# A change to a kernel

A Trainium2 kernel in Tile. Each change is traced through the code before it is run; then its result is given, and at the end why.

## The inputs

From the reference program:

~~~python
D_MODEL = 1024
BATCH = 1
SEQ = 256
DEPTH = 2
CTX_LEN = 256
GRID_W = 64
RMS_EPS = 1e-6
HEAD_DIM = 64
N_Q_HEADS = 8
N_KV_HEADS = 2
Q_PER_KV = N_Q_HEADS // N_KV_HEADS
ATTN_W = N_Q_HEADS * HEAD_DIM
KV_W = N_KV_HEADS * HEAD_DIM
Q_BLOCK = 128
ROPE_THETA = 10000.0
HYENA_W = 256
HYENA_ORDER = 2
HYENA_BANDS = 16
HYENA_POS_DIM = 1 + 2 * HYENA_BANDS
HYENA_HIDDEN = 64
HYENA_INNER = 2
HYENA_FILTER_OUT = HYENA_ORDER * 2 * HYENA_W
HYENA_DECAY_TARGET = 1e-2
HYENA_FAST_PCT = 0.3
HYENA_SLOW_PCT = 1.5
HYENA_MIN_DECAY = -math.log(HYENA_DECAY_TARGET) / HYENA_SLOW_PCT
HYENA_MAX_DECAY = -math.log(HYENA_DECAY_TARGET) / HYENA_FAST_PCT
POOL_W = 256
POOL_WINDOWS = (2, 4, 8, 16)
POOL_GROUP_W = POOL_W // len(POOL_WINDOWS)
GMLP_W = 256
GMLP_CHUNK = 128
GMLP_GROUPS = 4
GMLP_GROUP_W = GMLP_W // GMLP_GROUPS
N_BRANCH = 4
FFN_HIDDEN = ((8 * D_MODEL // 3 + 255) // 256) * 256
Q_OFF = 0
K_OFF = Q_OFF + ATTN_W
V_OFF = K_OFF + KV_W
HY_OFF = V_OFF + KV_W
~~~

The reference program's inputs, by name, type and shape:

~~~text
x: float32 [1, 256, 1024]
c: float32 [1, 1024]
ctx: float32 [1, 256, 1024]
c_ctx: float32 [1024]
w_mod: float32 [2, 1024, 6144]
b_mod: float32 [2, 6144]
norm1_w: float32 [2, 1024]
norm2_w: float32 [2, 1024]
w_in: float32 [2, 1024, 6400]
q_norm_w: float32 [2, 64]
k_norm_w: float32 [2, 64]
hy_conv_w: float32 [2, 3, 768]
hy_conv_b: float32 [2, 768]
hy_w1: float32 [2, 33, 64]
hy_b1: float32 [2, 64]
hy_w2: float32 [2, 2, 64, 64]
hy_b2: float32 [2, 2, 64]
hy_w3: float32 [2, 64, 1024]
hy_freq: float32 [2, 64]
hy_decay: float32 [2, 1024]
hy_skip: float32 [2, 2, 256]
pool_w: float32 [2, 4, 64, 64]
pool_scale: float32 [2, 256]
gm_norm_w: float32 [2, 256]
gm_ws: float32 [2, 4, 128, 128]
gm_bs: float32 [2, 4, 128]
w_br_attn: float32 [2, 512, 1024]
w_br_hyena: float32 [2, 256, 1024]
w_br_pool: float32 [2, 256, 1024]
w_br_gmlp: float32 [2, 256, 1024]
w_out: float32 [2, 1024, 1024]
ffn_w_gate: float32 [2, 1024, 2816]
ffn_w_up: float32 [2, 1024, 2816]
ffn_w_down: float32 [2, 2816, 1024]
final_norm_w: float32 [1024]
~~~

## The kernel

This version passes the check below. Parts that the changes do not touch are left out, as marked.

~~~python
import math
from collections import deque
from contextlib import ExitStack
import numpy as np
import concourse.bass as bass
import concourse.tile as tile
from concourse import mybir
from concourse._compat import with_exitstack
F32 = mybir.dt.float32
F32R = mybir.dt.float32r
BF16 = mybir.dt.bfloat16
AF = mybir.ActivationFunctionType
ALU = mybir.AluOpType
AX = mybir.AxisListType
P = 128
D = 1024
KT = D // P
DEPTH = 2
NCTX = 256
NX = 256
NTOK = NCTX + NX
HEADS = 8
HD = 64
FFN = 2816
NF = FFN // P
NFH = NF // 2
EPS = 1e-6
UNIT = 8 * P
TWO_PI_A = 6.28125
TWO_PI_B = float(np.float32(2 * math.pi - 6.28125))
TWO_PI_C = float(2 * math.pi - 6.28125 - float(np.float32(2 * math.pi - 6.28125)))
MAGIC = 12582912.0
TB = 41
KEEP = ("dft_f", "dft_i")
WB = (5, 4, 4)
LOOK = 2
LOADAT = 4
BUB = (4, 1)
REST = 1
HRATE = (1.0, 1.0)
QRATE = (1.4, 1.3)
ARATE = (0.7, 1.4)
QN = (3, 4)
LAG = (1, 2)
TILES0 = [(0, i) for i in (*range(16, 24), *range(24, 40), *range(44, 48))]
TILES1 = [(1, i) for i in (*range(40), *range(44, 48))]
MODT = TILES0 + TILES1
CHUNKS = [(0, (8 + i, 9 + i, i, i + 1)) for i in range(0, 8, 2)]
CHUNKS += [(l, tuple(range(4 * c, 4 * c + 4))) for l, c in ((0, 10), (1, 10))]
def f32(ap):
    return ap.bitcast(F32)
def unit_order():
    def mix(units, tiles):
        r, n = [], 0
        for i, u in enumerate(units):
            r.append(u)
            while n * len(units) < (i + 1) * len(tiles):
                r.append(("w_t", MODT.index(tiles[n])))
                n += 1
        return r
    o = []
    for l in range(DEPTH):
        def gates(b, js):
            return [(n, l, j + (10 + b * KT if n == "w_nar" else 0)) for j in js for n in ("w_nar", f"w_br{b}")]
# ... lines 65 to 81 left out
def trunk_kernel(ctx: ExitStack, tc: tile.TileContext, I, out: bass.AP):
    nc = tc.nc
    V, S, G, T, SY = nc.vector, nc.scalar, nc.gpsimd, nc.tensor, nc.sync
    cp = ctx.enter_context(tc.tile_pool(name="cp", bufs=1))
    xp = ctx.enter_context(tc.tile_pool(name="xp", bufs=1))
    wp = ctx.enter_context(tc.tile_pool(name="wp", bufs=3))
    tp = ctx.enter_context(tc.tile_pool(name="tp", bufs=TB))
    sp = ctx.enter_context(tc.tile_pool(name="sp", bufs=8))
    pm = ctx.enter_context(tc.tile_pool(name="pm", bufs=4, space=bass.MemoryType.PSUM))
    ps = ctx.enter_context(tc.tile_pool(name="ps", bufs=4, space=bass.MemoryType.PSUM))
    cnt = [0]
    def nm(s):
        cnt[0] += 1
        return f"{s}_{cnt[0]}"
    def t2(dt=F32, s="t"):
        return tp.tile([P, 512], dt, tag="t2", name=nm(s))
    def bank(s="m"):
        return pm.tile([P, 512], F32, tag="m", name=nm("pm" + s))
    def side(s="s"):
        return ps.tile([P, 512], F32, tag="s", name=nm("ps" + s))
    def small(shape, dt=F32, s="sm", bufs=None):
        return sp.tile(shape, dt, tag=s, name=nm(s), bufs=bufs)
    def const(name, shape, dt=F32):
        return cp.tile(shape, dt, tag=name, name=name)
    def load_const(name, shape):
        t = const(name, shape)
        SY.dma_start(out=t, in_=I[name])
        return t
    def split(hi, lo, src):
        S.copy(hi, src)
        V.tensor_sub(lo, src, f32(hi))
    order = unit_order()
    count = {"load": 0, "split": 0, "use": 0, "look": 0}
    raws, ready, later = {}, {}, []
    def load_next():
        i = count["load"]
        if i < len(order):
            count["load"] += 1
            src = I[order[i][0]][order[i][1:]]
            n = src.shape[-1]
            raw = wp.tile([P, UNIT], F32, tag="raw", bufs=WB[0], name=nm("raw"))
            SY.dma_start(out=raw[:, :n], in_=src)
            raws[i] = raw, n
    def split_next(rest=None):
        i = count["split"]
        if i < len(order):
            count["split"] += 1
            raw, n = raws.pop(i)
            if order[i][0] == "w_t":
                mod_tile(raw, order[i][1])
                ready[i] = None
            else:
                hi = wp.tile([P, UNIT], F32R, tag="whi", bufs=WB[1], name=nm("whi"))
                lo = wp.tile([P, UNIT], F32R, tag="wlo", bufs=WB[2], name=nm("wlo"))
                S.copy(hi[:, :n], raw[:, :n])
                def low():
                    V.tensor_sub(lo[:, :n], raw[:, :n], f32(hi[:, :n]))
                if rest is None:
                    low()
                else:
                    rest.append(low)
                ready[i] = hi, lo
            load_next()
    def take():
        i = count["use"]
        while count["split"] <= i:
            split_next()
        count["use"] += 1
        return ready.pop(i)
    def unit(*key):
        while order[count["use"]][0] == "w_t":
            take()
        assert order[count["use"]] == key, (order[count["use"]], key)
        return take()
    def flush():
        fs = later[:]
        later.clear()
        for f in fs:
            f()
    def done():
        while count["split"] < min(count["use"] + count["look"], len(order)):
            split_next()
        flush()
    def mm3(o, wh, wl, xh, xl, first, last):
        T.matmul(o, lhsT=wh, rhs=xh, start=first, stop=False)
        T.matmul(o, lhsT=wh, rhs=xl, start=False, stop=False)
        T.matmul(o, lhsT=wl, rhs=xh, start=False, stop=last)
    pa = load_const("pack_a", [P, 280])
    ccT = pa[:, 0:16].rearrange("p (k c) -> p k c", c=2)
# ... lines 171 to 181 left out
    invc = pb[:, 774:1286].rearrange("p (a b) -> p a b", a=2)
    ones = const("ones", [P, P])
    V.memset(ones, 1.0)
    halfexp = const("halfexp", [P, 8])
    V.memset(halfexp, -0.5)
# ... lines 187 to 191 left out
    def silu_rows():
        SY.dma_start(out=cb, in_=I["cc"].partition_broadcast(P))
    mod = [const(f"mod{l}", [P, 48, 2]) for l in range(DEPTH)]
    amod = {(l, w): const(f"amod{l}{w}", [P, KT, 2]) for l in range(DEPTH) for w in range(2)}
    def mod_tile(raw, n):
        l, i = MODT[n]
        for s in range(2):
            r = V.tensor_tensor_reduce(
                out=junk, in0=raw, in1=cb[:, s, :], scale=1.0, scalar=bmod[:, l, i : i + 1],
                op0=ALU.mult, op1=ALU.add, accum_out=mod[l][:, i, s : s + 1],
            )
            tc.keep_in_program_order(r)
        if i in (15, 39):
            w = i // 24
            V.scalar_tensor_tensor(
                amod[l, w], mod[l][:, i - 7 : i + 1, :], 1.0,
                nw[:, 2 * l + w, :].unsqueeze(2).to_broadcast([P, KT, 2]), op0=ALU.add, op1=ALU.mult,
            )
    mod_bank = {}
    chunks = deque()
    def chunk_load(c):
        for kt in range(KT):
            raw = t2(s="raw")
            k = kt % 2
            SY.dma_start(out=raw, in_=I["w_mod"][c, kt // 2][:, k * 512 : k * 512 + 512])
            chunks.append((c, kt, raw))
    def chunk_mods(n):
        for _ in range(min(n, len(chunks))):
            c, kt, raw = chunks.popleft()
            if kt == 0:
                mod_bank[c] = side("mod")
            o = mod_bank[c]
            for q in range(4):
                T.matmul(
                    o[32 * q : 32 * q + 32, :P], lhsT=csf[:, kt, :], rhs=raw[:, q * P : q * P + P],
                    start=(kt == 0), stop=(kt == KT - 1),
                )
            if kt == KT - 1:
                chunk_tail(c)
    def chunk_tail(c):
        l, tiles = CHUNKS[c]
        o = mod_bank.pop(c)
        tr = t2(s="modt")
        V.transpose(tr[:, :P], o[:, :P])
        trv = tr[:, :P].rearrange("p (b r) -> p b r", r=32)[:, :, 0:2]
        nb = 2 if c < 4 else 4
        for b in range(0, 4, nb):
            js = slice(tiles[b], tiles[b] + nb)
            V.tensor_add(
                mod[l][:, js, :], trv[:, b : b + nb, :], bmod[:, l, js].unsqueeze(2).to_broadcast([P, nb, 2])
            )
        if c < 4:
            js = slice(2 * c, 2 * c + 2)
            V.scalar_tensor_tensor(
                amod[0, 0][:, js, :], mod[0][:, 8 + 2 * c : 10 + 2 * c, :], 1.0,
                nw[:, 0, js].unsqueeze(2).to_broadcast([P, 2, 2]), op0=ALU.add, op1=ALU.mult,
            )
    def sumsq_add(x, acc, j, c0, c1):
        if j == 0:
            S.activation(acc[:, c0:c1], x[j][:, c0:c1], AF.Square)
        else:
            sq = t2(s="sq")
            S.activation(sq[:, c0:c1], x[j][:, c0:c1], AF.Square)
            V.tensor_add(acc[:, c0:c1], acc[:, c0:c1], sq[:, c0:c1])
    def last_sq(x, c0, c1):
        sq = t2(s="sq")
        S.activation(sq[:, c0:c1], x[KT - 1][:, c0:c1], AF.Square)
        return sq
    def sums_of(o, v, c0, c1, first, last):
        nt = (c1 - c0) // P
        for t in range(nt):
            sl = slice(c0 + t * P, c0 + t * P + P)
            T.matmul(
                o[:, t : t + 1], lhsT=v[:, sl], rhs=ones[:, 0:1],
                start=first and t == 0, stop=last and t == nt - 1,
            )
    def rstd(o, c0, c1):
        nt = (c1 - c0) // P
        r = small([P, 4], F32, "rs")
        V.tensor_scalar(r[:, :nt], o[:, :nt], 1.0 / D, EPS, op0=ALU.mult, op1=ALU.add)
        r2 = small([P, 4], F32, "rs")
        G.tensor_tensor(r2[:, :nt], r[:, :nt], halfexp[:, :nt], op=ALU.pow)
        return r2
    def rstd_bcast(r2, c0, c1):
        nt = (c1 - c0) // P
        dg = t2(s="dg")
        dgv = dg.rearrange("p (t m) -> p t m", m=P)
        V.tensor_tensor(
            dgv[:, :nt],
            ident.unsqueeze(1).to_broadcast([P, nt, P]),
            r2[:, :nt].unsqueeze(2).to_broadcast([P, nt, P]),
            op=ALU.mult,
        )
        rb = side("rb")
        T.matmul(rb[:, c0:c1], lhsT=ones, rhs=dg[:, : c1 - c0], start=True, stop=True)
        return rb
    def norm_tiles(l, which, x, rb, c0, c1, js, between=None):
        a = amod[l, which]
        spans = [(max(c0, 256 * k), min(c1, 256 * k + 256), k) for k in range(2)]
        spans = [v for v in spans if v[0] < v[1]]
        sl = slice(c0, c1)
        prev = None
        for j in list(js) + [None]:
            if j is not None:
                t, h = t2(s="nt"), t2(s="nh")
                hi = xp.tile([P, NTOK], F32R, tag=f"hh{j}", name=nm("hh"))
                lo = xp.tile([P, NTOK], F32R, tag=f"hl{j}", name=nm("hl"))
                short = j == js[0] and (between is None or j == 0)
                if not short:
                    V.tensor_mul(t[:, sl], x[j][:, sl], rb[:, sl])
                for a0, a1, k in spans:
                    sh = mod[l][:, 24 * which + j, k : k + 1]
                    if short:
                        V.scalar_tensor_tensor(
                            t[:, a0:a1], x[j][:, a0:a1], a[:, j, k : k + 1], rb[:, a0:a1], op0=ALU.mult, op1=ALU.mult
                        )
                        S.activation(hi[:, a0:a1], t[:, a0:a1], AF.Identity, bias=sh)
                        V.tensor_scalar(h[:, a0:a1], t[:, a0:a1], sh, None, op0=ALU.add)
                    else:
                        S.activation(h[:, a0:a1], t[:, a0:a1], AF.Identity, bias=sh, scale=a[:, j, k : k + 1])
                if not short:
                    S.copy(hi[:, sl], h[:, sl])
            if prev is not None:
                ph, phi, plo = prev
                if between is not None:
                    between(0)
                V.tensor_sub(plo[:, sl], ph[:, sl], f32(phi[:, sl]))
                if between is not None:
                    between(1)
                yield phi, plo
            if j is not None:
                prev = (h, hi, lo)
    def sin_of(o, col, r):
        a = t2(s="sa")
        V.tensor_scalar(a[:, :256], o, hy_b[:, col : col + 1], hy_b[:, 3:4], op0=ALU.add, op1=ALU.mult)
        k = t2(s="sk")
        V.tensor_scalar(k[:, :256], a[:, :256], 1.0 / (2 * math.pi), MAGIC, op0=ALU.mult, op1=ALU.add)
        V.tensor_scalar(k[:, :256], k[:, :256], MAGIC, None, op0=ALU.subtract)
        for c in (TWO_PI_A, TWO_PI_B, TWO_PI_C):
            V.scalar_tensor_tensor(a[:, :256], k[:, :256], -c, a[:, :256], op0=ALU.mult, op1=ALU.add)
        lim = 3.1415925
        V.tensor_scalar(a[:, :256], a[:, :256], lim, -lim, op0=ALU.min, op1=ALU.max)
        return lambda: S.activation(r[:, :256], a[:, :256], AF.Sin)
    hk = const("hyh", [P, 256])
    def mlp_gen():
        for i in range(3):
            o = bank("f")
            if i == 0:
                T.matmul(o[:, :256], lhsT=hy_w1, rhs=hy_zT, start=True, stop=True)
            else:
                T.matmul(o[:, :256], lhsT=hy_w2[:, i - 1, :], rhs=h[:, :256], start=True, stop=True)
            h = hk if i == 2 else t2(s="sr")
            sin = sin_of(o[:, :256], i, h)
            yield
            sin()
    dft = {}
    def split_const(name, nt):
        if name in dft:
            return dft[name]
        r = []
        for k in range(nt):
            raw = t2(s="dr")
            SY.dma_start(out=raw, in_=I[name][:, k, :])
            if name in KEEP:
                hi, lo = const(f"{name}h{k}", [P, 512], F32R), const(f"{name}l{k}", [P, 512], F32R)
                dft[name] = r
            else:
                hi, lo = t2(F32R, "dh"), t2(F32R, "dl")
            split(hi, lo, raw)
            r.append((hi, lo))
        return r
    spectra = {}
    flt = {}
    def filters_load(l):
        flt[l] = [t2(s="w3") for _ in range(2)], [], {}
        for o in range(2):
            SY.dma_start(out=flt[l][0][o], in_=I["hy_w3"][l, :, o * 512 : o * 512 + 512])
    def decay_load(l):
        for o in range(2):
            dec = t2(s="dec")
            SY.dma_start(out=dec, in_=I["hy_decay"][l, o * 512 : o * 512 + 512].partition_broadcast(P))
            flt[l][1].append(dec)
    def filter_mm(l, p, o):
        w3, _, f = flt[l]
        f[p, o] = side("pf")
        T.matmul(f[p, o], lhsT=hk[:, p * P : p * P + P], rhs=w3[o], start=True, stop=True)
    def filter_keep(l, p, o):
        f = flt[l][2]
        t = t2(s="fo")
        S.copy(t, f[p, o])
        f[p, o] = t
    def spectra_gen(l):
        decay_load(l)
        _, dec, fs = flt[l]
        for o in range(2):
            S.activation(dec[o], dec[o], AF.Abs)
        sd, abs_ = [], []
        for p in range(2):
            f = []
            s_, d_ = t2(s="fs"), t2(s="fd")
            for o in range(2):
                if l == 0:
                    if p:
                        filter_mm(l, p, o)
                    f.append(t2(s="fo"))
                else:
                    f.append(fs[p, o])
                win = t2(s="win")
                S.activation(win, dec[o], AF.Exp, scale=hy_negt[:, p : p + 1])
                V.tensor_mul(f[o], fs[p, o], win)
                if p == 0:
                    V.memset(f[o][0:1, 256:512], 0.0)
                V.tensor_add(s_[:, o * 256 : o * 256 + 256], f[o][:, :256], f[o][:, 256:])
                V.tensor_sub(d_[:, o * 256 : o * 256 + 256], f[o][:, :256], f[o][:, 256:])
                S.activation(f[o], f[o], AF.Abs)
            ab = t2(s="fa")
            for o in range(2):
                V.tensor_add(ab[:, o * 256 : o * 256 + 256], f[o][:, :256], f[o][:, 256:])
            abs_.append(ab)
            sd.append((s_, d_))
            yield
        tot = side("tot")
        for p in range(2):
            T.matmul(tot, lhsT=ones, rhs=abs_[p], start=(p == 0), stop=(p == 1))
        rec = t2(s="rec")
        V.reciprocal(rec, tot)
        yield
        fwd = split_const("dft_f", 2)
        nyq = split_const("dft_n", 1)[0]
        nyq = [tuple(t[:, 256 * k : 256 * k + 256] for t in nyq) for k in range(2)]
        skip = t2(s="skip")
        SY.dma_start(out=skip, in_=I["hy_skip"][l].partition_broadcast(P))
        parts = []
        for k in range(2):
            ps_ = []
            for p in range(2):
                V.tensor_mul(sd[p][k], sd[p][k], rec)
                if l == 0:
                    hi, lo = t2(F32R, "fh"), t2(F32R, "fl")
                else:
                    n = 4 + 2 * k + p
                    hi = xp.tile([P, NTOK], F32R, tag=f"hh{n}", name=nm("fh"))
                    lo = xp.tile([P, NTOK], F32R, tag=f"hl{n}", name=nm("fl"))
                split(hi, lo, sd[p][k])
                ps_.append((hi, lo))
            parts.append(ps_)
            if l == 0:
                if k == 0:
# ... lines 440 to 446 left out
    def spectrum_mm(l, name, parts, fwd, nyq):
        k, col, mat = {
            "A0": (0, 0, fwd), "A1": (0, 128, fwd), "B0": (1, 0, nyq), "B1": (1, 384, fwd), "C0": (0, 128, nyq)
        }[name]
        o = side("sp")
        for p in range(2):
            h, lo = mat[p]
            mm3(o, h[:, col : col + P], lo[:, col : col + P], *parts[k][p], p == 0, p == 1)
        spectra.setdefault(l, {})[name] = o
    def spectrum_out(l, name, skip):
        t = t2(s="spec")
        o = spectra[l][name]
        if name in ("A0", "A1", "C0"):
            V.tensor_add(t, o, skip)
        else:
            S.copy(t, o)
        spectra[l][name] = t
    def narrow_gen(key, hs, CS):
        hi, lo = unit(*key)
        o = bank("n")
        for k in range(KT):
            if k == KT // 2:
                yield
            hh, hl = hs[k]
            mm3(o[:, CS], hi[:, k * P : k * P + P], lo[:, k * P : k * P + P], hh[:, CS], hl[:, CS], k == 0, k == 7)
        done()
        return o
    def narrow(key, hs, CS):
        g = narrow_gen(key, hs, CS)
        while True:
            try:
                next(g)
            except StopIteration as e:
                return e.value
    def k_major(keys, acts, CS):
        us = [unit(*key) for key in keys]
        os_ = [bank("k") for _ in keys]
        acts = iter(acts)
        got = []
        def mm(n, k):
            hi, lo = us[n]
            mm3(
                os_[n][:, CS], hi[:, k * P : k * P + P], lo[:, k * P : k * P + P],
                got[k][0][:, CS], got[k][1][:, CS], k == 0, k == 7,
            )
        for k in range(KT):
            got.append(next(acts))
            if k:
                chunk_mods(REST)
# ... lines 496 to 498 left out
        for n in range(len(keys)):
# ... lines 500 to 503 left out
            count["use"] -= n + 1 - len(keys)
        return os_, got
    fill = deque()
    frac = [0.0]
    def pump(n):
        frac[0] += n
        while frac[0] >= 1.0 and fill:
            frac[0] -= 1.0
            try:
                next(fill[0])
            except StopIteration:
                fill.popleft()
        if not fill:
            frac[0] = 0.0
    def drain():
        while fill:
            pump(1)
    def fresh_x(js=range(KT)):
        r = []
        for j in js:
            t = t2(s="x")
            SY.dma_start(out=t, in_=I["xT"][:, j, :])
            r.append(t)
        return r
    def vec_load(l):
        vec = sp.tile([P, 1434], F32, tag="vec", name=nm("vec"), bufs=1)
        SY.dma_start(out=vec, in_=I["vec"][l])
        return vec
    start = ExitStack()
    start.enter_context(tc.manual_schedule())
    x = fresh_x()
    filters_load(0)
    for c in range(2):
        chunk_load(c)
        load_next()
    mlp = mlp_gen()
    tot = bank("ss")
    for j in range(KT):
        if j % 4 == 0:
            next(mlp)
        sq = t2(s="sq")
        S.activation(sq, x[j], AF.Square)
        T.matmul(tot, lhsT=ones, rhs=sq, start=(j == 0), stop=(j == KT - 1))
    r = small([P, 4], F32, "rs")
    for t in range(4):
        sl = slice(t * P, t * P + P)
        V.tensor_tensor_reduce(
            out=junk[:, :P], in0=tot[:, sl], in1=ident, scale=1.0 / D, scalar=EPS,
            op0=ALU.mult, op1=ALU.add, accum_out=r[:, t : t + 1],
        )
    r2 = small([P, 4], F32, "rs")
    G.tensor_tensor(r2, r, halfexp[:, :4], op=ALU.pow)
    next(mlp)
    next(mlp, None)
    rb = rstd_bcast(r2, 0, NTOK)
    chunk_mods(KT)
    filter_mm(0, 0, 0)
    filter_mm(0, 0, 1)
    chunk_load(2)
    rest = []
    split_next(rest)
    for l in range(DEPTH):
        full = l == 0
        C0 = 0 if full else NCTX
        CS = slice(C0, NTOK)
        tts = range(4) if full else range(2, 4)
        halves = [0, 1] if full else [1]
        nh = len(halves)
        hs = []
        def wide_gen(w, tset, ncols):
            os_ = {t: bank("w") for t in tset}
            for u in range(4):
                hi, lo = unit("w_wide", l, w, u)
                for k in range(2):
                    kt = 2 * u + k
                    hh, hl = hs[kt]
                    for t in tset:
                        n = ncols(t)
                        wh, wl = hi[:, k * 512 : k * 512 + n], lo[:, k * 512 : k * 512 + n]
                        sl = slice(t * P, t * P + P)
                        T.matmul(os_[t][:, :n], lhsT=hh[:, sl], rhs=wh, start=(kt == 0), stop=False)
                        T.matmul(os_[t][:, :n], lhsT=hh[:, sl], rhs=wl, start=False, stop=False)
                        T.matmul(os_[t][:, :n], lhsT=hl[:, sl], rhs=wh, start=False, stop=(kt == 7))
                    if k:
                        done()
                    yield os_
        w0 = wide_gen(0, range(4), lambda t: 512 if t in tts else 256)
        if l == 0:
            def between(after):
                if not after:
                    while rest:
                        rest.pop()()
            for g in range(4):
                if g == 0:
                    chunk_load(3)
                if g:
                    split_next(rest)
                if g == 3:
                    SY.dma_start(out=pb[:, 646:], in_=I["pack_b"][:, 646:])
                    vec = vec_load(0)
                    silu_rows()
                hs += norm_tiles(l, 0, x, rb, 0, NTOK, range(2 * g, 2 * g + 2), between)
                if g == 3:
                    count["look"] = LOOK
                os_ = next(w0)
                chunk_mods(KT)
                os_ = next(w0)
            start.close()
        else:
            for i, h in enumerate(norm_tiles(l, 0, x, rb, 0, NTOK, range(KT))):
                hs.append(h)
                os_ = next(w0)
                if i in (2, 3, 4):
                    spectrum_out(1, ("A0", "A1", "C0")[i - 2], flt[1][3])
        sg_ = spectra_gen(0) if l == 0 else iter(())
        kk = t2(s="kk").rearrange("p (t d) -> p t d", t=4)
        vst = small([P, 4, 2, P], F32R, "vst", 1)
        gv = [t2(s="gv") for _ in range(2)]
        for t in range(4):
            S.copy(kk[:, t, :], os_[t][:, 0:128])
            src = os_[t][:, 128:256].rearrange("p (g d) -> p g d", d=64)
            S.copy(vst[:, t, :, 0:64], src)
            if t in tts:
                S.copy(gv[t // 2][:, (t % 2) * 256 : (t % 2) * 256 + 256], os_[t][:, 256:])
            V.tensor_sub(vst[:, t, :, 64:128], src, f32(vst[:, t, :, 0:64]))
        gv = {t: gv[t // 2][:, (t % 2) * 256 : (t % 2) * 256 + 256] for t in tts}
        if l == 0:
            tc.keep_in_program_order(S.activation(cb, cb, AF.Silu))
        if l:
            vec = vec_load(l)
        cw = vec[:, 0:24].rearrange("p (a b) -> p a b", b=4)
        qkw = vec[:, 24:152].rearrange("p (a b) -> p a b", b=64)
# ... lines 636 to 648 left out
        def qk_sums(src, nh_, bias):
            n = nh_ * 64
            sq = t2(s="sq")
            S.activation(sq[:, :n], src, AF.Square)
            ss = small([P, 8], F32, "ss")
            V.reduce_sum(ss[:, :nh_], sq[:, :n].rearrange("p (h d) -> p h d", d=64), axis=AX.X)
            V.tensor_scalar(ss[:, :nh_], ss[:, :nh_], bias[0], bias[1], op0=ALU.mult, op1=ALU.add)
            r = small([P, 8], F32, "ss")
            G.tensor_tensor(r[:, :nh_], ss[:, :nh_], halfexp[:, :nh_], op=ALU.pow)
            return r
# ... lines 659 to 672 left out
            def tab(i):
                return rt[:, w, i, t - 2, :].unsqueeze(1).to_broadcast([P, nh_, 32])
# ... lines 675 to 683 left out
        def k_gen():
# ... lines 685 to 693 left out
            K2.extend(t2(F32R, "K2") for _ in range(2))
            kT = side("kT")
            for t in range(4):
                T.transpose(kT[:, t * P : t * P + P], kn[t][:, :P], ident)
            for g in range(2):
                src = kT[64 * g : 64 * g + 64, :]
                S.copy(K1[g][0:64], src)
                S.copy(K1[g][64:128], src)
            for g in range(2):
                src = kT[64 * g : 64 * g + 64, :]
# ... lines 704 to 707 left out
        def q_gen():
# ... lines 709 to 716 left out
            for hp in range(4):
                o = side("qT")
                for t in tts:
                    T.transpose(o[:, t * P : t * P + P], qn[t][:, hp * P : hp * P + P], ident)
                for b in range(2):
                    qst[2 * hp + b] = t2(F32R, "qst")
                rows = ((slice(0, 64), slice(64, 128)), (slice(64, 128), slice(0, 64)))
                for b, (hi_r, lo_r) in enumerate(rows):
                    S.copy(qst[2 * hp + b][hi_r, CS], o[hi_r, CS])
                for b, (hi_r, lo_r) in enumerate(rows):
                    q = qst[2 * hp + b]
# ... lines 728 to 730 left out
        def hyena_in_gen():
            for i in range(6):
                o = yield from narrow_gen(("w_nar", l, i), hs, CS)
                p = t2(s="hp")
                S.copy(p[:, CS], o[:, CS])
                zt = t2(s="hz")
                p3 = p.rearrange("p (s t) -> p s t", t=256)[:, halves[0] :, :]
                z3 = zt.rearrange("p (s t) -> p s t", t=256)[:, halves[0] :, :]
                S.activation(zt[:, CS], o[:, CS], AF.Identity, bias=cw[:, i, 3:4], scale=cw[:, i, 1:2])
                V.scalar_tensor_tensor(
                    z3[:, :, 1:], p3[:, :, :255], cw[:, i, 0:1], z3[:, :, 1:], op0=ALU.mult, op1=ALU.add
                )
                V.scalar_tensor_tensor(
                    z3[:, :, :255], p3[:, :, 1:], cw[:, i, 2:3], z3[:, :, :255], op0=ALU.mult, op1=ALU.add
                )
                z.append(zt)
                yield
        br = [None] * 10
        def pool_gen(i):
            o = yield from narrow_gen(("w_nar", l, 8 + i), hs, CS)
            pad = small([P, 2, 272], F32, "pad", 1)
            G.memset(pad, 0.0)
            S.copy(pad[:, halves[0] :, 8:264], o.rearrange("p (s t) -> p s t", t=256)[:, halves[0] :, :])
            zc = pad[:, halves[0] :, 8:264]
            a = small([P, 2, 272], F32, "pad2", 1)
            b = small([P, 2, 272], F32, "pad3", 1)
            hsl = slice(halves[0], 2)
            G.tensor_add(a[:, hsl, 1:272], pad[:, hsl, 0:271], pad[:, hsl, 1:272])
            w2 = a
            G.tensor_add(b[:, hsl, 2:271], a[:, hsl, 1:270], a[:, hsl, 3:272])
            if i == 0:
                tops = ((slice(0, 64), a), (slice(64, 128), b))
            else:
                G.tensor_add(a[:, hsl, 4:269], b[:, hsl, 2:267], b[:, hsl, 6:271])
                G.tensor_add(b[:, hsl, 8:264], a[:, hsl, 4:260], a[:, hsl, 12:268])
                tops = ((slice(0, 64), a), (slice(64, 128), b))
            d = t2(s="pd")
            d3 = d.rearrange("p (s t) -> p s t", t=256)[:, halves[0] :, :]
# ... lines 769 to 776 left out
        def pool_out(i):
            o = side("pl")
            T.matmul(o[:, CS], lhsT=plw[:, i, :], rhs=pooled[i][:, CS], start=True, stop=True)
            y = t2(s="py")
            S.activation(y[:, CS], o[:, CS], AF.Copy, scale=pls[:, i : i + 1])
            hi, lo = t2(F32R, "plh"), t2(F32R, "pll")
            split(hi[:, CS], lo[:, CS], y[:, CS])
            br[6 + i] = (hi, lo)
        vn = {}
        def gm_norm():
# ... lines 787 to 791 left out
            ve = small([P, 4], F32, "ve", 2)
            tsl = slice(tts[0], 4)
            V.tensor_scalar(ve[:, tsl], mv[:, tsl, 1], EPS, None, op0=ALU.add)
            rv = small([P, 4], F32, "rv", 2)
            G.tensor_tensor(rv[:, tsl], ve[:, tsl], halfexp[:, tsl], op=ALU.pow)
# ... lines 797 to 802 left out
        def gm_gen(i):
            if i == 0:
                gm_norm()
            o = yield from narrow_gen(("w_nar", l, 6 + i), hs, CS)
            u = t2(s="gu")
            S.copy(u[:, CS], o[:, CS])
            mx = side("mx")
            for b in range(2):
                g = 2 * i + b
                for t in tts:
                    T.matmul(
                        mx[64 * b : 64 * b + 64, t * P : t * P + P],
                        lhsT=vn[t][:, g * 64 : g * 64 + 64], rhs=gws[:, g, :], start=True, stop=True,
                    )
            y = t2(s="gy")
            V.tensor_tensor(
                y[:, CS].rearrange("p (t m) -> p t m", m=P),
                mx[:, CS].rearrange("p (t m) -> p t m", m=P),
                gmb[:, i, :].unsqueeze(1).to_broadcast([P, len(tts), P]),
                op=ALU.add,
            )
            V.tensor_mul(y[:, CS], y[:, CS], u[:, CS])
# ... lines 825 to 830 left out
        merged = []
        def gates_gen(b, js, final=False):
            k0, k1 = ktb[b]
            nk = k1 - k0
            for j in js:
                o = yield from narrow_gen(("w_nar", l, 10 + b * KT + j), hs, CS)
                th = t2(s="th")
                S.activation(th[:, CS], o[:, CS], AF.Tanh, scale=0.5)
                hi, lo = unit(f"w_br{b}", l, j)
                o = bank("b")
                for k in range(nk):
                    c = slice(k * P, k * P + P)
                    mm3(
                        o[:, CS], hi[:, c], lo[:, c],
                        br[k0 + k][0][:, CS], br[k0 + k][1][:, CS], k == 0, k == nk - 1,
                    )
                done()
                first = m[j] is None
                if first:
                    m[j] = t2(s="mg")
                def add(j=j, th=th, o=o, first=first):
                    dst = m[j] if first else th
                    V.scalar_tensor_tensor(dst[:, CS], th[:, CS], 1.0, o[:, CS], op0=ALU.add, op1=ALU.mult)
                    if not first:
                        V.tensor_add(m[j][:, CS], m[j][:, CS], th[:, CS])
                    if final:
                        h_, l_ = t2(F32R, "mgh"), t2(F32R, "mgl")
                        S.activation(h_[:, CS], m[j][:, CS], AF.Copy, scale=0.5)
                        V.scalar_tensor_tensor(
                            l_[:, CS], m[j][:, CS], 0.5, f32(h_[:, CS]), op0=ALU.mult, op1=ALU.subtract
                        )
                        merged.append((h_, l_))
                later.append(add)
                yield
        def pool_outs():
            pool_out(0)
            pool_out(1)
            yield
        def chain(*gens):
            for g in gens:
                yield from g
        for _ in chain(hyena_in_gen(), gm_gen(0), gm_gen(1), pool_gen(0), pool_gen(1)):
            next(sg_, None)
        for _ in sg_:
            pass
        def weave(a, b):
            for i, _ in enumerate(b):
                if i % 3 == 2:
                    next(a, None)
                yield
            yield from a
        fill.extend([weave(k_gen(), gates_gen(3, range(KT))), pool_outs()])
        spec = spectra[l]
        def hyena_gen():
            fwd = split_const("dft_f", 2)
            inv = split_const("dft_i", 2)
            def token_major(tiles, tt):
                o = side("tm")
                for s in halves:
                    for c in range(2):
                        T.transpose(
                            o[:, s * 256 + c * P : s * 256 + c * P + P],
                            tiles[c][:, s * 256 + tt * P : s * 256 + tt * P + P],
                            ident,
                        )
                return o
            ut = []
            x1t = []
            for tt in range(2):
                o = token_major(z[0:2], tt)
                hi, lo = t2(F32R, "uh"), t2(F32R, "ul")
                split(hi[:, CS], lo[:, CS], o[:, CS])
                ut.append((hi, lo))
            yield
            for tt in range(2):
                o = token_major(z[2:4], tt)
                t = t2(s="x1t")
                S.copy(t[:, CS], o[:, CS])
                x1t.append(t)
            yield
            def seqs(t):
                return t.rearrange("p (s c) -> p s c", c=256)[:, halves[0] :, :]
            for od in range(2):
                def kb(name):
                    return spec[name][:, od * 256 : od * 256 + 256].unsqueeze(1).to_broadcast([P, nh, 256])
                ysp = [None] * 4
                for f in range(2):
                    us = []
                    for im in range(2):
                        o = side("U")
                        col = im * 256 + f * P
                        for k in range(2):
                            h, lo = fwd[k]
                            mm3(
                                o[:, CS], h[:, col : col + P], lo[:, col : col + P],
                                ut[k][0][:, CS], ut[k][1][:, CS], k == 0, k == 1,
                            )
                        us.append(o)
                    kc = "C0" if f == 0 else "A1"
                    for im, (ka, kb_, op) in enumerate(((f"A{f}", f"B{f}", ALU.subtract), (f"B{f}", kc, ALU.add))):
                        a, b = t2(s="ya"), t2(s="yb")
                        V.tensor_mul(seqs(a), seqs(us[0]), kb(ka))
# ... lines 933 to 940 left out
                if od == 0:
                    nut = []
                    for tt in range(2):
                        o = side("iv")
                        for k in order:
                            h, lo = inv[k // 2]
# ... lines 947 to 978 left out
        for _ in hyena_gen():
# ... lines 980 to 982 left out
        for os_ in wide_gen(1, tts, lambda t: 512):
# ... lines 984 to 989 left out
        for _ in range(len(tts) + QN[l]):
# ... lines 991 to 1006 left out
        def att_scale(e, den, nk):
            rd = small([P, 1], F32, "rd")
            V.reciprocal(rd, den)
            S.activation(e[:, :nk], e[:, :nk], AF.Copy, scale=rd)
# ... lines 1011 to 1080 left out
        for _ in gates_gen(0, range(KT), True):
            pass
        flush()
        def residual(o, j, gi):
            for k in halves:
                sl = slice(k * 256, k * 256 + 256)
                V.scalar_tensor_tensor(
                    x[j][:, sl], o[:, sl], mod[l][:, gi * 8 + j, k : k + 1], x[j][:, sl], op0=ALU.mult, op1=ALU.add
                )
# ... lines 1090 to 1092 left out
        os_, _ = k_major([("w_out", l, j) for j in range(3)], merged, CS)
# ... lines 1094 to 1111 left out
        r2 = rstd(so, C0, NTOK)
# ... lines 1113 to 1115 left out
        rb = rstd_bcast(r2, C0, NTOK)
# ... lines 1117 to 1129 left out
        def final_weigh(j):
            xw[j] = t2(s="xw")
            S.activation(xw[j][:, CS], x[j][:, CS], AF.Copy, scale=nw[:, 2 * DEPTH, j : j + 1])
        def final_turn(j):
            for t in range(NX // P):
                if j % 4 == 0:
                    fin[t, j // 4] = side("fin")
                c = (j % 4) * P
                T.transpose(fin[t, j // 4][:, c : c + P], xw[j][:, C0 + t * P : C0 + t * P + P], ident)
# ... lines 1139 to 1188 left out
        r2 = rstd(so, C0, NTOK)
# ... lines 1190 to 1215 left out
    r, col = np.meshgrid(np.arange(4, dtype=np.float32), np.arange(64, dtype=np.float32), indexing="ij")
# ... lines 1217 to 1223 left out
        lo = np.clip(p - win // 2, 0, n)
        hi = np.clip(p + win - win // 2, 0, n)
# ... lines 1226 to 1246 left out
def _layout(i):
    L = DEPTH
    def a(n):
        return np.asarray(i[n])
    def feat(v):
        return v.reshape(v.shape[:-1] + (-1, P)).swapaxes(-1, -2)
    def cols(w):
        k, n = w.shape[1:]
        return w.reshape(L, k // P, P, n // P, P).transpose(0, 3, 2, 1, 4)
    def blocks(w):
        k, n = w.shape[1:]
        t = w.reshape(L, k // P, P, n // P, P).transpose(0, 3, 1, 2, 4).reshape(L, -1, 8, P, P)
        return t.transpose(0, 1, 3, 2, 4).reshape(L, -1, P, 1024)
# ... lines 1260 to 1276 left out
    wide = np.concatenate([kc, np.arange(640, 768), np.arange(2048, 2304), qc])
# ... lines 1278 to 1308 left out
    def rows(v):
        return np.broadcast_to(v[:, None], (L, P) + v.shape[1:])
# ... lines 1311 to 1316 left out
def _pack(o):
    def side(names):
        r = []
        for n in names:
            v = o.pop(n)
            v = v.reshape(v.shape[0], -1)
            r.append(np.concatenate([v, np.zeros((P - v.shape[0], v.shape[1]), np.float32)]))
        return np.concatenate(r, axis=1)
    o["pack_a"] = side(["ccT", "bmod", "nw", "ident"])
    o["pack_b"] = side(["hy_zT", "hy_w1", "hy_w2", "hy_b", "hy_negt", "rope", "invc"])
    return o
def kernel(**inputs):
# ... lines 1329 to 1333 left out
    aps = {
        k: nc.dram_tensor(f"in_{k}", v.shape, F32, kind="ExternalInput").ap() for k, v in arrays.items()
    }
    out = nc.dram_tensor("out", (NX, D), F32, kind="ExternalOutput").ap()
# ... lines 1338 to 1342 left out
~~~

## The check

Each version is built for the chip and then run in the instruction-level simulator with its race detector on. The run must end, and the outputs must be finite and agree with the reference within bounds. A version can fail by a data race, a semaphore race, a deadlock, NaN or inf, wrong values, a read of memory that it has not written, or a refusal by the build. The simulator fills memory that was never written with NaN and refuses most reads of bytes that still belong to an earlier tile. Tile gives a tile its slot at its first write; tiles of one tag take their slots in the order in which the code first writes them, while other ready work may be reordered; a deadlock over slots is found when the kernel is built.

## Change 1, to the kernel above

~~~diff
--- before.py
+++ after.py
@@ -273,6 +273,8 @@
         G.tensor_tensor(r2[:, :nt], r[:, :nt], halfexp[:, :nt], op=ALU.pow)
         return r2
     def rstd_bcast(r2, c0, c1):
+        return rstd_spread(rstd_diag(r2, c0, c1), c0, c1)
+    def rstd_diag(r2, c0, c1):
         nt = (c1 - c0) // P
         dg = t2(s="dg")
         dgv = dg.rearrange("p (t m) -> p t m", m=P)
@@ -282,6 +284,8 @@
             r2[:, :nt].unsqueeze(2).to_broadcast([P, nt, P]),
             op=ALU.mult,
         )
+        return dg
+    def rstd_spread(dg, c0, c1):
         rb = side("rb")
         T.matmul(rb[:, c0:c1], lhsT=ones, rhs=dg[:, : c1 - c0], start=True, stop=True)
         return rb
@@ -321,17 +325,19 @@
                 yield phi, plo
             if j is not None:
                 prev = (h, hi, lo)
-    def sin_of(o, col, r):
+    def sin_gen(o, col, r):
         a = t2(s="sa")
         V.tensor_scalar(a[:, :256], o, hy_b[:, col : col + 1], hy_b[:, 3:4], op0=ALU.add, op1=ALU.mult)
         k = t2(s="sk")
         V.tensor_scalar(k[:, :256], a[:, :256], 1.0 / (2 * math.pi), MAGIC, op0=ALU.mult, op1=ALU.add)
         V.tensor_scalar(k[:, :256], k[:, :256], MAGIC, None, op0=ALU.subtract)
+        yield
         for c in (TWO_PI_A, TWO_PI_B, TWO_PI_C):
             V.scalar_tensor_tensor(a[:, :256], k[:, :256], -c, a[:, :256], op0=ALU.mult, op1=ALU.add)
         lim = 3.1415925
         V.tensor_scalar(a[:, :256], a[:, :256], lim, -lim, op0=ALU.min, op1=ALU.max)
-        return lambda: S.activation(r[:, :256], a[:, :256], AF.Sin)
+        yield
+        S.activation(r[:, :256], a[:, :256], AF.Sin)
     hk = const("hyh", [P, 256])
     def mlp_gen():
         for i in range(3):
@@ -341,9 +347,7 @@
             else:
                 T.matmul(o[:, :256], lhsT=hy_w2[:, i - 1, :], rhs=h[:, :256], start=True, stop=True)
             h = hk if i == 2 else t2(s="sr")
-            sin = sin_of(o[:, :256], i, h)
-            yield
-            sin()
+            yield from sin_gen(o[:, :256], i, h)
     dft = {}
     def split_const(name, nt):
         if name in dft:
@@ -381,6 +385,8 @@
         S.copy(t, f[p, o])
         f[p, o] = t
     def spectra_gen(l):
+        if l == 0:
+            filters_load(l)
         decay_load(l)
         _, dec, fs = flt[l]
         for o in range(2):
@@ -391,8 +397,7 @@
             s_, d_ = t2(s="fs"), t2(s="fd")
             for o in range(2):
                 if l == 0:
-                    if p:
-                        filter_mm(l, p, o)
+                    filter_mm(l, p, o)
                     f.append(t2(s="fo"))
                 else:
                     f.append(fs[p, o])
@@ -410,6 +415,8 @@
             abs_.append(ab)
             sd.append((s_, d_))
             yield
+            if l == 0:
+                yield
         tot = side("tot")
         for p in range(2):
             T.matmul(tot, lhsT=ones, rhs=abs_[p], start=(p == 0), stop=(p == 1))
@@ -532,17 +539,31 @@
     start = ExitStack()
     start.enter_context(tc.manual_schedule())
     x = fresh_x()
-    filters_load(0)
     for c in range(2):
         chunk_load(c)
         load_next()
     mlp = mlp_gen()
     tot = bank("ss")
+    warm = bank("w")
+    wide = t2(s="wide")
+    V.memset(wide, 1.0)
+    def dense(n):
+        for _ in range(n):
+            T.matmul(warm, lhsT=ones, rhs=wide, start=True, stop=True)
+    dense(2)
+    next(mlp)
+    next(mlp)
+    dense(1)
     for j in range(KT):
-        if j % 4 == 0:
-            next(mlp)
         sq = t2(s="sq")
         S.activation(sq, x[j], AF.Square)
+        if j == 3:
+            next(mlp)
+        if j in (4, 6):
+            held = sq
+            continue
+        if j in (5, 7):
+            V.tensor_add(sq, held, sq)
         T.matmul(tot, lhsT=ones, rhs=sq, start=(j == 0), stop=(j == KT - 1))
     r = small([P, 4], F32, "rs")
     for t in range(4):
@@ -553,12 +574,10 @@
         )
     r2 = small([P, 4], F32, "rs")
     G.tensor_tensor(r2, r, halfexp[:, :4], op=ALU.pow)
-    next(mlp)
-    next(mlp, None)
-    rb = rstd_bcast(r2, 0, NTOK)
+    dense(1)
+    dg = rstd_diag(r2, 0, NTOK)
     chunk_mods(KT)
-    filter_mm(0, 0, 0)
-    filter_mm(0, 0, 1)
+    rb = rstd_spread(dg, 0, NTOK)
     chunk_load(2)
     rest = []
     split_next(rest)
@@ -605,6 +624,7 @@
                 hs += norm_tiles(l, 0, x, rb, 0, NTOK, range(2 * g, 2 * g + 2), between)
                 if g == 3:
                     count["look"] = LOOK
+                next(mlp, None)
                 os_ = next(w0)
                 chunk_mods(KT)
                 os_ = next(w0)
~~~

### Trace

1. Hunks in order.
- `rstd_bcast` becomes `rstd_diag` (an SBUF `t2` tile `dg`) and `rstd_spread` (PSUM `side`, tag "s").
- `sin_of` becomes `sin_gen`, with two yields and then the `Sin`.
- `mlp_gen` delegates to it, so it yields twice per layer. It uses PSUM tag "m" (`bank("f")`), `sa`, `sk`, `sr` and `hk`.
- `spectra_gen` calls `filters_load(0)`, calls `filter_mm` for both p when l is 0, and yields once more per p.
- The prologue drops the early filter load and adds `warm = bank("w")` (tag "m"), `wide` (tag "t2") and `dense`. It moves the `next(mlp)` calls and pairs squares 4+5 and 6+7.
- The early `filter_mm` calls go, and `rb` comes after `chunk_mods(KT)`.
- The g loop gains `next(mlp, None)` ahead of the first `next(w0)`.

2. The split of `rstd_bcast`. `dg` is written by the vector engine over `dgv[:, :nt]`, with nt = 4 and so all 512 columns, and `rb` reads `dg[:, : c1 - c0]`, also 512. Between them `chunk_mods(8)` opens one `side("mod")` and closes it through `chunk_tail`, which reads it. `rb` is then the next of four "s" slots. The later callers still get both halves through `rstd_bcast`. The split itself is sound.

3. Paired squares. At j = 4, `held = sq` and `continue`. At j = 5, `V.tensor_add(sq, held, sq)` runs and the matmul takes the sum. Trips 6 and 7 do the same. Matmuls are issued at j = 0, 1, 2, 3, 5, 7, with `start` at 0 and `stop` at 7. The sum over eight tiles is kept. The in-place add has identical ranges for input and output, so there is no shifted overlap. Values agree apart from rounding.

4. `dense`. `wide` is filled by `V.memset(wide, 1.0)` before the first matmul, and `ones` by its own memset. Each matmul writes 512 fp32 columns, one bank, with `start=True, stop=True`. Nobody reads `warm`, so its contents do not matter. Its slot is held until the last `dense(1)`, after the rstd power is issued.

5. How far does each `next(mlp)` go? Per layer i the generator emits a matmul into a new `bank("f")`, the add/mul and the two `k` steps, a yield, the three subtractions and clamp, a yield, then `Sin`.
- Call 1 (after `dense(2)`): f0 matmul, `k` of layer 0.
- Call 2: clamp of layer 0.
- Call 3 (j == 3): `Sin` of layer 0, f1 matmul, `k` of layer 1.
- Call 4 (g = 0): clamp of layer 1.
- Call 5 (g = 1): `Sin` of layer 1, f2 matmul, `k` of layer 2.
- Call 6 (g = 2): clamp of layer 2.
- Call 7 (g = 3): `Sin` into `hk`, then exhaustion, which the `None` default absorbs.
So `hk` is complete before `spectra_gen` first calls `filter_mm`, and no layer is left unrun.

6. Is `flt[0]` filled before it is read? `filters_load(l)` now comes first in `spectra_gen(0)` and sets `flt[l]`. Then `decay_load` appends to it, and `filter_mm(l, p, o)` writes `f[p, o]` before `V.tensor_mul(f[o], fs[p, o], win)` reads it; `fs` is that same dictionary. The extra yields only stretch the generator, and `for _ in sg_: pass` runs it out. Part of `spectra_gen` is left out; nothing printed there conflicts.

7. Slots of tag "m", which has `bufs=4`. First writes in code order: `warm` (`dense(2)`), f0 (call 1), `tot` (j = 0), f1 (call 3). All four slots are taken with no eviction. By g = 0 each is finished with: `warm` has had its last matmul, f0 and f1 have been read by the first `tensor_scalar` of `sin_gen`, and `tot` has been read by the four reductions. The four `bank("w")` tiles of `w0` can therefore take the slots at g = 0.

8. When are the `w0` banks given back? `os_ = {t: bank("w") for t in tset}` with `tset = range(4)`, and at kt = 0 the loop `for t in tset` writes all four. The `yield os_` is inside `for k in range(2)`, so each `next(w0)` does one kt. Group g does kt = 2g and 2g+1. The last accumulating matmul is `stop=(kt == 7)`, at g = 3. The readers, `S.copy(kk[:, t, :], os_[t][:, 0:128])` and the copies and the `V.tensor_sub` after it, come after the g loop. From kt = 0 until those reads all four slots are occupied.

9. What does call 5 need? At g = 1, `next(mlp, None)` stands before `os_ = next(w0)`. It emits `T.matmul(o[:, :256], lhsT=hy_w2[:, i - 1, :], ...)` for i = 2 into a fresh `bank("f")`, f2. That is the fifth live tile on four slots: w-t0 to w-t3 plus f2. Its first write must wait for a release of a `w0` bank, and that requires the kt = 2 to 7 matmuls and the copies that follow.

10. Can the tensor engine do kt = 2 to 7 first? This region lies under `start.enter_context(tc.manual_schedule())`, closed by `start.close()` only after the g loop. Its name and use say that instructions keep the written order. The kt = 2 matmuls stand behind the f2 matmul on the tensor queue, and the Trainium skill's TensorE page says that matmuls start and complete in program order, only weight loads being pulled ahead. So f2 waits for the copies, the copies wait for kt = 7, and kt = 7 is queued behind f2. That closes a cycle.

11. Did the earlier version have this? There all three f banks were written before `w0` began: two through the j loop and the third by the `next(mlp)` after the rstd power. Moving the third layer into the group loop is what brings in the fifth live tile. Step 7's clean start does not help, since the shortage arises one group later.

12. Weighing. Values, first writes and operands of the new code check out. The deciding fault is the f2 bank at g = 1: five live tiles of tag "m" on four slots, with the releasing work behind the waiting matmul. It does not depend on timing. The forecast is a deadlock over PSUM slots, found when the kernel is built.

Verdict before the run: it deadlocks (chance of passing: 9 in 100).

### Result

The version deadlocked.

~~~text
DeadlockException: Deadlock detected!
Tile pad_257_1226 (needed by I-1227, InstMemset from kernel.py::772) is waiting for a slot of tag 'pad' of pool 'sp' (bufs=1); all of that tag's slots are held by pad_251_1186.
Tile vec_1598_7583 (needed by I-7584, InstDMACopy from kernel.py::537) is waiting for a slot of tag 'vec' of pool 'sp' (bufs=1); all of that tag's slots are held by vec_117_570.
Tile raw_131_627 (needed by I-628, InstDMACopy from kernel.py::123) is waiting for a slot of tag 'raw' of pool 'wp' (bufs=5); all of that tag's slots are held by raw_103_477, raw_116_567, raw_128_621, raw_62_271, raw_87_383.
Tile pmf_96_405 (needed by I-406, InstMatmult from kernel.py::348) is waiting for a slot of tag 'm' of pool 'pm' (bufs=4); all of that tag's slots are held by pmw_79_314, pmw_80_315, pmw_81_316, pmw_82_317.
If the tiles on a line above must be live at the same time, raise bufs= for their tag or give some of them another tag.
  line 1358, in kernel: with tile.TileContext(nc) as tc:
~~~

## Trying a fix

Steps 9 and 10 found it: `pmf_96_405` is f2, whose matmul I-406 waits for tag 'm' (bufs=4), held by the `w0` banks `pmw_79_314` to `pmw_82_317`. The repair tried here places f2 elsewhere; `ps` has room since the early `filter_mm` banks went, and PSUM has no ninth bank.

~~~diff
--- before.py
+++ after.py
@@ -342,5 +342,5 @@
     def mlp_gen():
         for i in range(3):
-            o = bank("f")
+            o = side("f")
             if i == 0:
                 T.matmul(o[:, :256], lhsT=hy_w1, rhs=hy_zT, start=True, stop=True)
~~~

At g = 1 the "s" slots hold `rb` and f2; after f2 is read, `chunk_mods` opens one `mod` bank. Even unread, that makes three of four. f0 and f1 are read before `rb` is written. The `w0` banks then have tag "m" to themselves. The open risk is tag "t2": the two added yields stretch `spectra_gen` over later tiles, partly in left-out lines, and a shortage there could have been hidden. Chance of passing: 85 in 100.

The patched version passed the check.

The pass confirms that the one-line patch cures the build fault and that "t2", the risk the forecast named, has slots enough in the checked version, which was not run on a chip. The spread of the layers over the groups stays; the f tiles now share the four "s" slots with `mod` and `rb`. Running layer 2 before `w0` opens would also remove the fifth live tile of tag "m", but it was not run, and it takes most of that spread back. The other hunks were not tested alone.

## Why change 1 failed

Tile frees a slot only after a tile's last access, so where the written order is kept, a new tile's first write must not stand ahead, on the same engine, of work that has to run before its slot is freed. The slot counts come from the code and the message; the kept order is read from `manual_schedule`. Before the change all three f banks were written before `w0` opened.

On a chip. The build stops while the instructions are being ordered, so no program exists and nothing reaches a chip.

On a chip. The build stops while the instructions are being ordered, so no program exists and nothing reaches a chip.

The trace in hindsight. The forecast of a deadlock was right, and by the real cause. Steps 8 to 10 decided it. The calls of `next(mlp)` in step 5 recount correctly, and so do the six matmuls into `tot` in step 3 and the four early "m" tiles in step 7.

Step 10 rested on a guess, that `manual_schedule` keeps the written order ("Its name and use say"); the result agrees with it. Step 6 left part of `spectra_gen` open. The failing build could not settle that; the patched version keeps those hunks and passes. The trace did not foresee the `pad`, `vec` and `raw` waits, which were gone once the f tiles had moved.

To carry over. When a change moves a step that opens a tile into code kept in written order, count the live tiles of that tag at that point, on each trip of a loop. Where all slots are held, check whether the work that frees one is written after the new tile's first write.
